# A change to a kernel

A Trainium2 kernel in Tile for eight cores. Each change is traced through the code before it is run; then its result is given, and at the end why.

## The inputs

From the reference program:

~~~python
D_MODEL = 2048
BATCH = 1
SEQ = 512
DEPTH = 2
CTX_LEN = 256
GRID_W = 64
D_MIX = D_MODEL
POOL_WIDTH = D_MIX // 4
POOL_WINDOWS = (2, 4, 8, 16)
POOL_GROUPS = 4
FNET_WIDTH = D_MIX // 4
FNET_HEADS = 4
MLA_HEADS = 8
QK_NOPE_DIM = 128
QK_ROPE_DIM = 64
QK_HEAD_DIM = QK_NOPE_DIM + QK_ROPE_DIM
V_HEAD_DIM = 128
MLA_WIDTH = MLA_HEADS * V_HEAD_DIM
Q_LORA_RANK = D_MODEL // 4
KV_LORA_RANK = D_MODEL // 4
N_FREQ_PER_AXIS = QK_ROPE_DIM // 4
ROPE_THETA = 10000.0
EPS = 1e-6
Q_BLOCK = 128
SM_SCALE = QK_HEAD_DIM ** -0.5
OFF_POOL = 0
OFF_POOL_GATE = OFF_POOL + POOL_WIDTH
OFF_FNET = OFF_POOL_GATE + POOL_WIDTH
OFF_FNET_GATE = OFF_FNET + FNET_WIDTH
OFF_CQ = OFF_FNET_GATE + FNET_WIDTH
OFF_CKV = OFF_CQ + Q_LORA_RANK
OFF_KROPE = OFF_CKV + KV_LORA_RANK
OFF_MLA_GATE = OFF_KROPE + QK_ROPE_DIM
D_IN = OFF_MLA_GATE + MLA_WIDTH
kernel_name = 'hybrid_pool_fnet_mla_diffusion_block'
_drawn_inputs = setup_float32
def setup_float32(seed: int = 0) -> dict:
    key = jax.random.key(0)
    ks = jax.random.split(key, 20)
    f32 = jnp.float32
    nrm = lambda k, shape, s: jax.random.normal(k, shape, f32) * s
    gpc = POOL_WIDTH // POOL_GROUPS
    gfc = FNET_WIDTH // FNET_HEADS
    return {
        'x': nrm(ks[0], (BATCH, SEQ, D_MODEL), 1.0),
        'c': nrm(ks[1], (BATCH, D_MODEL), 1.0),
        'ctx': nrm(ks[2], (BATCH, CTX_LEN, D_MODEL), 1.0),
        'c_ctx': nrm(ks[3], (D_MODEL,), 1.0),
        'norm_w': 1.0 + nrm(ks[4], (DEPTH, D_MODEL), 0.02),
        'w_ada': nrm(ks[5], (DEPTH, D_MODEL, 3 * D_MODEL), 0.5 * D_MODEL ** -0.5),
        'b_ada': nrm(ks[6], (DEPTH, 3 * D_MODEL), 0.02),
        'w_in': nrm(ks[7], (DEPTH, D_MODEL, D_IN), D_MODEL ** -0.5),
        'pool_w': nrm(ks[8], (DEPTH, POOL_GROUPS, gpc, gpc), gpc ** -0.5),
        'pool_scale': 1.0 + nrm(ks[9], (DEPTH, POOL_WIDTH), 0.1),
        'fnet_w': nrm(ks[10], (DEPTH, FNET_HEADS, gfc, gfc), gfc ** -0.5),
        'q_norm_w': 1.0 + nrm(ks[11], (DEPTH, Q_LORA_RANK), 0.02),
        'w_uq': nrm(ks[12], (DEPTH, Q_LORA_RANK, MLA_HEADS * QK_HEAD_DIM), Q_LORA_RANK ** -0.5),
        'kv_norm_w': 1.0 + nrm(ks[13], (DEPTH, KV_LORA_RANK), 0.02),
        'w_ukv': nrm(ks[14], (DEPTH, KV_LORA_RANK, MLA_HEADS * (QK_NOPE_DIM + V_HEAD_DIM)), KV_LORA_RANK ** -0.5),
        'q_head_norm_w': 1.0 + nrm(ks[15], (DEPTH, QK_HEAD_DIM), 0.02),
        'k_head_norm_w': 1.0 + nrm(ks[16], (DEPTH, QK_HEAD_DIM), 0.02),
        'w_out': nrm(ks[17], (DEPTH, D_MIX, D_MODEL), D_MIX ** -0.5),
    }
def setup_float32(seed=0):
    import zlib
    import numpy as np
    out = dict(_drawn_inputs(seed))
    spreads = {}
    factors = {'ctx': 8.0,
     'c_ctx': 3.013,
     'norm_w': 8.0,
     'b_ada': 4.193,
     'pool_scale': 4.31,
     'q_norm_w': 8.0,
     'w_uq': 4.451,
     'kv_norm_w': 8.0,
     'q_head_norm_w': 8.0,
     'k_head_norm_w': 8.0}
    for name, (base, spread) in spreads.items():
        noise = np.random.default_rng([zlib.crc32(name.encode()), seed]).standard_normal(out[name].shape)
        drawn = base * np.exp(spread * noise) if base else spread * noise
        out[name] = __import__('jax').numpy.asarray(drawn.astype(out[name].dtype))
    for name, factor in factors.items():
        out[name] = (out[name] * factor).astype(out[name].dtype)
    return out
def setup_inputs():
    return {k: jnp.asarray(v).astype(jnp.bfloat16) for k, v in setup_float32(0).items()}
~~~

## The kernel

This version passes the check below. Parts that the changes do not touch are left out, as marked.

~~~python
import math
import numpy as np
import concourse.bass as bass
from concourse import mybir
from concourse.libnrt import PhysicalAddress, get_dma_mask_from_physical, logical_to_physical_core_id
from concourse.kernels.custom_comms.operand import DstId, remote_transfer
F32 = mybir.dt.float32
F16 = mybir.dt.float16
U16 = mybir.dt.uint16
BF = mybir.dt.bfloat16
ACT = mybir.ActivationFunctionType
ALU = mybir.AluOpType
AX = mybir.AxisListType
ALLC = ("core_a", "core_b", "hbm")
QUAD = ("core_b", "hbm")
NX, NCTX, NT = 512, 256, 768
D = 2048
EPS = 1e-6
HS = 2.0 ** -8
QS = 2.0 ** -5
KS = 2.0 ** -4
CS = 2.0 ** -4
OFF_C, OFF_KR, OFF_MG = 2048, 3072, 3136
GROUP = [list(range(8))]
def input_shard_spec():
    return {
        "x": (None, None, ALLC),
        "ctx": (None, None, ALLC),
        "norm_w": (None, ALLC),
        "pool_w": (None, QUAD, None, None),
        "pool_scale": (None, QUAD),
        "fnet_w": (None, QUAD, None, None),
        "w_uq": (None, None, ALLC),
        "w_ukv": (None, None, ALLC),
        "w_out": (None, None, ALLC),
    }
# ... lines 37 to 94 left out
def kernel(tc, ins, outs):
# ... lines 96 to 103 left out
    V, S, P = nc.vector, nc.scalar, nc.tensor
    SYNC = mybir.DependencyInfo(mybir.DependencyClass.Sync, mybir.DependencyReason.DATA)
    queue = []
    def after(a, b):
        tc.add_manual_dep(a.ins, b.ins.name, SYNC, reason="pace the loads")
    def ld(out, in_, paced=True, start=None):
        d = nc.sync.dma_start(out=out, in_=in_)
        if start is not None:
            after(d, start)
        if paced:
            if len(queue) >= 2:
                after(d, queue[-2])
            queue.append(d)
        return d
    with tc.sbuf_pool(name="const", bufs=1) as cp, \
# ... lines 119 to 124 left out
        def bank(dt=F32):
            return pp.tile([128, 512 if dt == F32 else 1024], dt, name="bank", tag="bank")
        def exchange(dst, src, pat, stream):
            with tc.collective(replica_groups=GROUP, shared_outs=[dst], sems=1, stream=stream) as cc:
                (recv,) = cc.sems
                inc = cc.remote_dma_broadcast_einops(dst, src, remote_sem=recv, repeat=pat)
                cc.wait_inc(recv, inc, acquire=[dst])
        def const_col(v, name):
            t = cp.tile([128, 1], F32, name=name)
            V.memset(t[:], v)
            return t[:, 0:1]
        rows = cp.tile([32, 128], BF, name="rows")
        S.dma_start(out=rows[0:16, :], in_=ins["c"].rearrange("b (k p) -> (b k) p", p=128))
        S.dma_start(out=rows[16:32, :], in_=ins["c_ctx"].rearrange("(k p) -> k p", p=128))
        def ada_rows(l):
            t = cp.tile([4, 256], BF, name=f"arows{l}")
            eng = nc.sync if l else S
            eng.dma_start(out=t[3:4, :], in_=ins["norm_w"][l:l + 1, :])
            eng.dma_start(out=t[0:3, :], in_=ins["b_ada"][l].rearrange("(k x) -> k x", k=3)[:, bass.ds(pid * 256, 256)])
            return t
        ident = cp.tile([128, 128], F16, name="ident")
        ld(ident[:], tab["ident"][:], False)
        x_sb = tp.tile([128, 6, 256], BF, name="x_sb", tag="e")
# ... lines 148 to 151 left out
        def load_ada(l, t, g, paced=True, start=None):
            src = ins["w_ada"][l].rearrange("(k p) (g x) -> p k g x", p=128, g=3)
            ld(t[:, :, g * 256:(g + 1) * 256], src[:, :, g, bass.ds(pid * 256, 256)], paced, start)
        wada0 = wp.tile([128, 16, 768], BF, name="wada", tag="wada")
        load_ada(0, wada0, 1, False)
        load_ada(0, wada0, 0, False)
        rows2 = cp.tile([26, 128], BF, name="rows2")
        V.memset(rows2[:], 0.0)
        def row_loads():
            for b, name in ((0, "q_norm_w"), (8, "kv_norm_w")):
                ld(rows2[b:b + 8, :], ins[name].rearrange("l (d p) -> (l d) p", p=128), False)
            for b, name in ((16, "q_head_norm_w"), (18, "k_head_norm_w")):
                ld(rows2[b:b + 2, :], ins[name][:, 0:128], False)
                ld(rows2[b + 4:b + 6, 0:64], ins[name][:, 128:192], False)
            ld(rows2[24:26, :], ins["pool_scale"][:, :], False)
        win = [wp.tile([128, 16, 640], BF, name="win0", tag="win"), None]
        PART = {"c": 0, "u": 128, "g": 256, "m": 384}
        def load_win(l, part, paced=True, start=None):
            t = win[l]
            src = ins["w_in"][l].rearrange("(k p) j -> p k j", p=128)
            off = {"c": pid * 128 + OFF_C, "u": off_u, "g": off_u + 512, "m": pid * 128 + OFF_MG}
            if part != "k":
                o = PART[part]
                ld(t[:, :, o:o + 128], src[:, :, bass.ds(off[part], 128)], paced, start)
            else:
                ld(t[:, :, 512:576], src[:, :, OFF_KR:OFF_KR + 64], paced, start)
        def swap_rotary(l, behind):
            kr = win[l][:, :, 512:576].rearrange("p k (h b j) -> p k h b j", h=2, b=2)
            ro = win[l][:, :, 576:640].rearrange("p k (h b j) -> p k h b j", h=2, b=2)
            for h in range(2):
                for b in range(2):
                    after(V.tensor_copy(out=ro[:, :, h, b, :], in_=kr[:, :, h, 1 - b, :]), behind)
        def load_mix(l):
            uq = wp.tile([128, 4, 192], BF, name="uq", tag="uq")
            ld(uq[:], ins["w_uq"][l].rearrange("(k p) j -> p k j", p=128))
            ukv = wp.tile([128, 4, 256], BF, name="ukv", tag="ukv")
            ld(ukv[:], ins["w_ukv"][l].rearrange("(k p) j -> p k j", p=128))
            pw = wp.tile([128, 2, 128], BF, name="pw", tag="pw")
            ld(pw[:, 0, :], ins["pool_w"][l, 0])
            ld(pw[:, 1, :], ins["fnet_w"][l, 0])
            return uq, ukv, pw
        def load_wout(l, start=None):
            t = wp.tile([128, 16, 256], BF, name="wout", tag="wout")
            ld(t[:], ins["w_out"][l].rearrange("(k p) j -> p k j", p=128), True, start)
            return t
        load_win(0, "c", False)
        row_loads()
        arows1 = ada_rows(1)
# ... lines 200 to 205 left out
        ones_bf = cp.tile([128, 128], BF, name="ones_bf")
        V.memset(ones_bf[:], 1.0)
        fill_bf = cp.tile([128, 512], BF, name="fill_bf")
        V.memset(fill_bf[:], 0.0)
        ident_bf = cp.tile([128, 128], BF, name="ident_bf")
        V.tensor_copy(out=ident_bf[:], in_=ident[:])
        ident_f = cp.tile([128, 128], F32, name="ident_f")
        V.tensor_copy(out=ident_f[:], in_=ident[:])
        ps = bank(BF)
        P.transpose(ps[:, 0:32], rows[0:32, :], ident_bf[0:32, 0:32])
        ccol = cp.tile([128, 32], F32, name="ccol")
        V.tensor_copy(out=ccol[:], in_=ps[:, 0:32])
        sc = cp.tile([128, 16, 2], F16, name="sc")
        e32 = cp.tile([128, 32], F32, name="e32")
        V.tensor_scalar(out=e32[:], in0=ccol[:], scalar1=-44.0, scalar2=None, op0=ALU.max)
        S.activation(e32[:], e32[:], ACT.Exp, scale=-1.0)
        V.tensor_scalar(out=e32[:], in0=e32[:], scalar1=1.0, scalar2=None, op0=ALU.add)
        V.reciprocal(e32[:], e32[:])
        V.tensor_tensor(out=sc[:].rearrange("p k v -> p v k"),
                        in0=ccol[:].rearrange("p (v k) -> p v k", v=2),
                        in1=e32[:].rearrange("p (v k) -> p v k", v=2), op=ALU.mult)
        xT = ap.tile([128, 2, NT], BF, name="xT")
        for d in range(2):
            ps = bank(BF)
            for t in range(6):
                P.transpose(ps[:, t * 128:(t + 1) * 128], x_sb[:, t, d * 128:(d + 1) * 128], ident_bf[:])
            V.tensor_copy(out=xT[:, d, :], in_=ps[:, 0:768])
        def ada_cols(src, l):
            ps = bank(BF)
            for d in range(2):
                P.transpose(ps[:, 4 * d:4 * d + 4], src[:, d * 128:(d + 1) * 128], ident_bf[0:4, 0:4])
            t = cp.tile([128, 8], F32, name=f"acols{l}")
            V.tensor_copy(out=t[:].rearrange("p (k d) -> p d k", d=2),
                          in_=ps[:, 0:8].rearrange("p (d k) -> p d k", d=2))
            return t
        def ada(w, groups, modc, acols):
            ps = bank()
            for g in groups:
                for k in range(16):
                    P.matmul(ps[:, 2 * g:2 * g + 2], w[:, k, g * 128:(g + 1) * 128], sc[:, k, :],
                             start=(k == 0), stop=(k == 15))
            if callable(acols):
                acols = acols()
            for g in groups:
                V.tensor_scalar(out=modc[:, g, :], in0=ps[:, 2 * g:2 * g + 2], scalar1=acols[:, g:g + 1],
                                scalar2=None, op0=ALU.add)
            return acols
        def scale_cols(modc, acol, acols):
            for d in range(2):
                V.tensor_scalar(out=acol[:, d, :], in0=modc[:, 2 + d, :], scalar1=1.0,
                                scalar2=acols[:, 6 + d:7 + d], op0=ALU.add, op1=ALU.mult)
            V.tensor_scalar(out=acol[:], in0=acol[:], scalar1=HS, scalar2=None, op0=ALU.mult)
        def gate_cols(modc, gcol):
            V.tensor_scalar(out=gcol[:], in0=modc[:, 4:6, :], scalar1=1.0 / CS, scalar2=None, op0=ALU.mult)
        def tok(i):
            return slice(256 * i, 256 * i + 256)
        def token_sums(parts, dst):
            ps = bank()
            for t in range(2):
                for j, sq in enumerate(parts):
                    P.matmul(ps[:, t:t + 1], sq[:, t * 128:(t + 1) * 128], ones_bf[:, 0:1],
                             start=(j == 0), stop=(j == len(parts) - 1))
            return V.tensor_copy(out=dst, in_=ps[:, 0:2])
        def h_squares(i, xsrc):
            parts = []
            for d in range(2):
                sq = tp.tile([128, 256], BF, name=f"sqx{d}", bufs=2)
                S.activation(sq[:], xsrc[:, d, tok(i)], ACT.Square)
                parts.append(sq)
            hs = tp.tile([128, 520], F16, name="hs", bufs=3)
            token_sums(parts, hs[:, 516:520].bitcast(F32))
            return hs
        def h_send(l, i, xsrc, hs):
            modc, acol, _ = mods[l]
            v = 1 if i == 0 else 0
            for d in range(2):
                V.tensor_scalar(out=hs[:, d * 258:d * 258 + 256], in0=xsrc[:, d, tok(i)],
                                scalar1=acol[:, d, v:v + 1], scalar2=None, op0=ALU.mult)
            V.tensor_copy(out=hs[:, 0:516].rearrange("p (d f) -> p d f", d=2)[:, :, 256:258], in_=modc[:, 0:2, :])
            H = ap.tile([128, 8, 520], F16, name="H", tag=f"H{i}")
            exchange(H[:].bitcast(U16), hs[:].bitcast(U16), "R p f -> S p R f", f"h{i}")
            return H
        def spread(col, dst, scale, bias):
            ps = bank()
            for t in range(2):
                P.matmul(ps[:, t * 128:(t + 1) * 128], col[:, t:t + 1].to_broadcast([128, 128]), ident_f[:],
                         start=True, stop=True)
            S.activation(dst, ps[:, 0:256], ACT.Ln, scale=scale, bias=c_eps)
            if bias is None:
                S.activation(dst, dst, ACT.Exp, scale=-0.5)
            else:
                S.activation(dst, dst, ACT.Exp, scale=-0.5, bias=bias)
        def make_rstd(L, i):
            col = tp.tile([128, 2], F32, name="rcol", bufs=2)
            V.tensor_reduce(out=col[:], in_=L.H[i][:, :, 516:520].bitcast(F32).rearrange("p r t -> p t r"),
                            op=ALU.add, axis=AX.X)
            spread(col, L.rstd[:, tok(i)], 1.0 / D, c_lnh)
        def warm(ps, n):
            for _ in range(n):
                P.matmul(ps[:, 0:512], ones_bf[:], fill_bf[:], start=True, stop=True)
        mods = [(cp.tile([128, 6, 2], F32, name=f"modc{l}"), cp.tile([128, 2, 2], F32, name=f"acol{l}"),
                 cp.tile([128, 2, 2], F32, name=f"gcol{l}")) for l in range(2)]
        hs0 = [h_squares(i, xT) for i in range(3)]
        acols0 = ada(wada0, (2, 3), mods[0][0], lambda: ada_cols(arows0, 0))
        scale_cols(mods[0][0], mods[0][1], acols0)
        ada(wada0, (0, 1), mods[0][0], acols0)
        H0s = [h_send(0, i, xT, hs0[i]) for i in range(3)]
        cols = cp.tile([128, 26], F32, name="cols")
        def wide_cols(behind):
            ps = bank(BF)
            P.transpose(ps[:, 0:26], rows2[0:26, :], ident_bf[0:26, 0:26])
            after(V.tensor_copy(out=cols[:], in_=ps[:, 0:26]), behind)
        def prep_small(l, pw, behind):
            colh = tp.tile([64, 2], F16, name="colh")
            after(V.tensor_copy(out=colh[:, 0:1], in_=cols[0:64, 20 + l:21 + l]), behind)
            V.tensor_copy(out=colh[:, 1:2], in_=cols[0:64, 22 + l:23 + l])
            pwh = tp.tile([128, 2, 128], F16, name="pwh")
            after(V.tensor_copy(out=pwh[:], in_=pw[:]), behind)
            ps = bank()
            P.matmul(ps[:, 0:2], perm, colh[:], start=True, stop=True)
            wr = cp.tile([128, 2], F32, name=f"wr{l}")
            V.tensor_copy(out=wr[:], in_=ps[:, 0:2])
            rk = wp.tile([128, 96], F16, name="ropekw", tag="ropekw", bufs=2)
            V.tensor_scalar(out=rk[:], in0=ropek[:], scalar1=wr[:, 1:2], scalar2=KS, op0=ALU.mult, op1=ALU.mult)
            wkq = cp.tile([128, 1], F32, name=f"wkq{l}")
            V.tensor_tensor(out=wkq[:], in0=cols[:, 16 + l:17 + l], in1=cols[:, 18 + l:19 + l], op=ALU.mult)
            scol = cp.tile([128, 1], F32, name=f"scol{l}")
            V.scalar_tensor_tensor(out=scol[:], in0=cols[:, 24 + l:25 + l], scalar=mask[:, 0:1], in1=mask[:, 1:2],
                                   op0=ALU.mult, op1=ALU.add)
            rq = wp.tile([128, 768], F16, name="ropeq", tag="ropeq", bufs=2)
            V.tensor_scalar(out=rq[:], in0=rope, scalar1=wr[:, 0:1], scalar2=None, op0=ALU.mult)
            return rq, rk, wkq, pwh, scol
        def prep_mix(l, pwh):
            ps = bank()
            P.matmul(ps[:, 0:128], chan[:, 0, :], pwh[:, 0, :], start=True, stop=False)
            P.matmul(ps[:, 0:128], chan[:, 1, :], pwh[:, 1, :], start=False, stop=True)
            P.matmul(ps[:, 128:256], chan[:, 2, :], pwh[:, 1, :], start=True, stop=True)
            rm = wp.tile([128, 256], F16, name="rm", tag="rm", bufs=2)
            V.tensor_copy(out=rm[:], in_=ps[:, 0:256])
            return rm
        def prep_big(l, uq, ukv, behind):
            wq = wp.tile([128, 4, 256], F16, name="wq", tag="wq", bufs=2)
            wkv = wp.tile([128, 4, 256], F16, name="wkv", tag="wkv", bufs=2)
            for k in range(4):
                after(V.tensor_scalar(out=wkv[:, k, :], in0=ukv[:, k, :], scalar2=None, op0=ALU.mult,
                                      scalar1=cols[:, 8 + 4 * l + k:9 + 4 * l + k]), behind)
            for k in range(4):
                after(V.tensor_scalar(out=wq[:, k, 0:192], in0=uq[:, k, :], scalar1=cols[:, 4 * l + k:4 * l + k + 1],
                                      scalar2=QS, op0=ALU.mult, op1=ALU.mult), behind)
            s5 = wq[:, :, 128:192].rearrange("p k (h b j) -> p k h b j", h=2, b=2)
            d5 = wq[:, :, 192:256].rearrange("p k (h b j) -> p k h b j", h=2, b=2)
            for h in range(2):
                V.tensor_copy(out=d5[:, :, h, 0, :], in_=s5[:, :, h, 1, :])
                V.tensor_copy(out=d5[:, :, h, 1, :], in_=s5[:, :, h, 0, :])
            return wq, wkv
        class Layer:
            pass
        def start_layer(l, H, xT):
            L = Layer()
            L.l, L.H, L.xT = l, H, xT
            L.full = l == 0
            L.w = win[l]
            L.b = 13 * l
            L.rstd = ap.tile([128, NT], F32, name="rstd", tag="rstd")
            L.bias = {}
            L.C = [None] * 3
            L.CM = [None] * 3
            L.qsc = [None] * 3
            L.tops = {}
            L.zq = [None] * 3
            L.zcol = [None] * 3
            L.sbc = ap.tile([128, NT], F32, name="sbc", tag="sbc")
            L.uT = ap.tile([128, NT], F16, name="uT", tag="uT")
            L.qn = ap.tile([128, NT], F16, name="qn", tag="qn")
            L.qr = ap.tile([64, NT], F16, name="qr", tag="qr")
            L.kn = ap.tile([128, NT], F16, name="kn", tag="kn")
            L.kr = ap.tile([64, NT], F16, name="kr", tag="kr")
            L.vt = ap.tile([128, 6, 128], F16, name="vt", tag="vt")
            L.mg = ap.tile([128, NT], F16, name="mg", tag="mg")
            L.gg = ap.tile([128, NT], F16, name="gg", tag="gg")
            L.KR = ap.tile([128, 8, 96], F16, name="KR", tag="KR")
            L.vv = ap.tile([128, 6, 256], F16, name="vv", tag="vv")
            L.CA, L.acc = {}, {}
            return L
        def project(L, part, chunks, hook=None):
            o = PART[part]
            two = len(chunks) == 2
            ps = pw2.tile([128, 1024], F32, name="wide", tag="wide") if two else bank()
# ... lines 394 to 403 left out
            if part not in L.bias:
                L.bias[part] = cp.tile([128, 2], F32, name=f"bc{part}{L.l}")
# ... lines 406 to 408 left out
        def scaled(L, ps, chunks):
            n = 256 * len(chunks)
            t = tp.tile([128, 512], F32, name="t", bufs=2)
            o = 256 * chunks[0]
            if len(chunks) == 2:
                V.tensor_tensor(out=t[:].rearrange("p (b f) -> p b f", b=2),
                                in0=ps[:].rearrange("p (b f) -> p b f", b=2)[:, :, 0:256],
                                in1=L.rstd[:, o:o + n].rearrange("p (b f) -> p b f", b=2), op=ALU.mult)
            else:
                V.tensor_tensor(out=t[:, 0:n], in0=ps[:, 0:n], in1=L.rstd[:, o:o + n], op=ALU.mult)
            return t, n, o
        def bcol(L, part, chunks):
            v = 1 if chunks[0] == 0 else 0
            return L.bias[part][:, v:v + 1]
        def latent_mm(L, i):
            return project(L, "c", [i])
        def latent_out(L, i, ps):
            t, n, o = scaled(L, ps, [i])
            bc = bcol(L, "c", [i])
            cs = tp.tile([128, 260], F16, name="cs", bufs=3)
            sq = tp.tile([128, 256], BF, name="sqc", bufs=2)
            S.activation(sq[:], t[:, 0:n], ACT.Square, bias=bc)
            S.activation(cs[:, 0:256], t[:, 0:n], ACT.Identity, bias=bc)
            return cs, sq
        def latent_send(L, i, cs, sq):
            L.sent = token_sums([sq], cs[:, 256:260].bitcast(F32))
            C = ap.tile([128, 8, 260], F16, name="C", tag=f"C{i}")
            exchange(C[:].bitcast(U16), cs[:].bitcast(U16), "R p f -> S p R f", f"c{i}")
            L.C[i] = C
        def rotary(L, rk):
            HK = tp.tile([128, 16, 98], F16, name="HK", tag="e")
            for i in range(3):
                after(V.tensor_copy(
                    out=HK[:, :, 32 * i:32 * i + 32].rearrange("p (r d) f -> p r d f", d=2),
                    in_=L.H[i][:, :, 0:516].rearrange("p r (d f) -> p r d f", d=2)[:, :, :, bass.ds(pid * 32, 32)]),
# ... lines 444 to 446 left out
            rsk = tp.tile([128, 96], F32, name="rsk")
            for i in range(3):
                after(V.tensor_copy(out=rsk[:, 32 * i:32 * i + 32], in_=L.rstd[:, bass.ds(pid * 32 + 256 * i, 32)]),
                      L.sent)
            ps = bank()
            for k in range(16):
                P.matmul(ps[:, 0:98], L.w[:, k, 512:640], HK[:, k, :], start=(k == 0), stop=(k == 15))
            bk = tp.tile([128, 2], F32, name="bk")
            V.tensor_copy(out=bk[:], in_=ps[:, 96:98])
            krp = tp.tile([128, 96], F32, name="krp")
            V.tensor_tensor(out=krp[:], in0=ps[:, 0:96], in1=rsk[:], op=ALU.mult)
            V.tensor_scalar(out=krp[:, 0:32], in0=krp[:, 0:32], scalar1=bk[:, 1:2], scalar2=None, op0=ALU.add)
            V.tensor_scalar(out=krp[:, 32:96], in0=krp[:, 32:96], scalar1=bk[:, 0:1], scalar2=None, op0=ALU.add)
            krw = tp.tile([128, 96], F16, name="krw")
            V.tensor_tensor(out=krw[:], in0=krp[:], in1=rk[:], op=ALU.mult)
            ks = tp.tile([128, 96], F16, name="ks")
            V.tensor_copy(out=ks[64:128, :], in_=krp[0:64, :])
            return krw, ks
        def rotary_fold(L, krw, ks):
            ps = bank()
            P.matmul(ps[0:64, 0:96], fold, krw[:], start=True, stop=True)
            V.tensor_copy(out=ks[0:64, :], in_=ps[0:64, 0:96])
            exchange(L.KR[:], ks[:], "R p f -> S p R f", "kr")
        def mixer_in(L, chunks, hook=None):
            ps = project(L, "u", chunks, hook)
            t, n, o = scaled(L, ps, chunks)
            S.activation(L.uT[:, o:o + n], t[:, 0:n], ACT.Identity, bias=bcol(L, "u", chunks))
        def gate(L, part, chunks, g, cs):
# ... lines 475 to 477 left out
            e = tp.tile([128, 512], F32, name="e", tag="e2")
            V.tensor_scalar(out=e[:, 0:n], in0=t[:, 0:n], scalar1=bc, scalar2=-44.0, op0=ALU.add, op1=ALU.max)
            S.activation(e[:, 0:n], e[:, 0:n], ACT.Exp, scale=-1.0)
            S.activation(e[:, 0:n], e[:, 0:n], ACT.Ln, bias=c_one)
# ... lines 482 to 485 left out
            V.scalar_tensor_tensor(out=g[:, o:o + n], in0=t[:, 0:n], scalar=bc, in1=e[:, 0:n],
                                   op0=ALU.add, op1=ALU.mult)
        def latent_norms(L):
            zc = tp.tile([128, 6], F32, name="zc")
            zq = cp.tile([128, 6], F32, name=f"zq{L.l}")
            for i in range(3):
                V.tensor_reduce(out=zc[:, 2 * i:2 * i + 2], op=ALU.add, axis=AX.X,
                                in_=L.C[i][:, 4:8, 256:260].bitcast(F32).rearrange("p r t -> p t r"))
            for i in range(3):
                spread(zc[:, 2 * i:2 * i + 2], L.sbc[:, tok(i)], 1.0 / 512, None)
            zcol = cp.tile([128, 6], F32, name=f"zcol{L.l}")
            S.activation(zcol[:], zc[:], ACT.Ln, scale=1.0 / 512, bias=c_eps)
            S.activation(zcol[:], zcol[:], ACT.Exp, scale=-0.5)
            for i in range(3):
                V.tensor_reduce(out=zq[:, 2 * i:2 * i + 2], op=ALU.add, axis=AX.X,
                                in_=L.C[i][:, 0:4, 256:260].bitcast(F32).rearrange("p r t -> p t r"))
            L.zcol, L.zq = zcol, zq
        def keys(L, i, wkv, wkq):
            skv = tp.tile([128, 256], BF, name="skv", bufs=2)
            S.activation(skv[64:128, :].rearrange("p (r f) -> p r f", r=8), L.KR[64:128, :, 32 * i:32 * i + 32],
                         ACT.Square)
            pk = bank()
            for k in range(4):
                P.matmul(pk[:, 0:256], wkv[:, k, 0:128], L.C[i][:, 4 + k, 0:256], start=(k == 0), stop=(k == 3))
            k1 = tp.tile([128, 256], F16, name="k1", bufs=3)
            V.tensor_tensor(out=k1[:], in0=pk[:, 0:256], in1=L.sbc[:, tok(i)], op=ALU.mult)
            s1 = tp.tile([128, 256], BF, name="s1", bufs=3)
            V.tensor_tensor(out=s1[:], in0=k1[:], in1=k1[:], op=ALU.mult)
            return k1, s1, skv
        def keys_norm(L, i, k1, s1, skv, wkq):
            pa = bank()
            P.matmul(pa[:, 0:256], ones_bf[:], s1[:], start=True, stop=False)
            P.matmul(pa[:, 0:256], ones_bf[64:128, :], skv[64:128, :], start=False, stop=True)
            rr = tp.tile([128, 256], F32, name="rr", bufs=2)
            S.activation(rr[:], pa[:, 0:256], ACT.Ln, scale=1.0 / 192, bias=c_eps)
            S.activation(rr[:], rr[:], ACT.Exp, scale=-0.5)
            V.scalar_tensor_tensor(out=L.kn[:, tok(i)], in0=k1[:], scalar=wkq[:, 0:1], in1=rr[:],
                                   op0=ALU.mult, op1=ALU.mult)
            V.scalar_tensor_tensor(out=L.kr[:, tok(i)].rearrange("p (r f) -> p r f", r=8),
                                   in0=L.KR[0:64, :, 32 * i:32 * i + 32], scalar=1.0 / KS,
                                   in1=rr[0:64, :].rearrange("p (r f) -> p r f", r=8), op0=ALU.mult, op1=ALU.mult)
        def values(L, i, wkv):
            ps = bank()
            for t in range(2):
                for k in range(4):
                    P.matmul(ps[:, t * 128:(t + 1) * 128], L.C[i][:, 4 + k, t * 128:(t + 1) * 128],
                             wkv[:, k, 128:256], start=(k == 0), stop=(k == 3))
            for t in range(2):
                S.activation(L.vt[:, 2 * i + t, :], ps[:, t * 128:(t + 1) * 128], ACT.Copy,
                             scale=L.zcol[:, 2 * i + t:2 * i + t + 1])
        def queries(L, i, wq, rq):
            ps = bank()
            for h in range(2):
                for k in range(4):
                    P.matmul(ps[:, 256 * h:256 * h + 256], wq[:, k, 128 * h:128 * h + 128], L.C[i][:, k, 0:256],
                             start=(k == 0), stop=(k == 3))
            s1 = tp.tile([128, 256], BF, name="s1", bufs=3)
            s2 = tp.tile([64, 256], BF, name="s2", bufs=2)
            S.activation(s1[:], ps[:, 0:256], ACT.Square)
            S.activation(s2[:], ps[0:64, 256:512], ACT.Square)
            qt = tp.tile([128, 256], F16, name="qt", bufs=2)
            V.tensor_tensor(out=qt[:], in0=ps[:, 256:512], in1=rq[:, tok(i)], op=ALU.mult)
            V.tensor_copy(out=L.qn[:, tok(i)], in_=ps[:, 0:256])
            return s1, s2, qt
        def queries_norm(L, i, s1, s2, qt):
            ps = bank()
            for t in range(2):
                P.matmul(ps[:, t:t + 1], s1[:, t * 128:(t + 1) * 128], ones_bf[:, 0:1], start=True, stop=False)
                P.matmul(ps[:, t:t + 1], s2[:, t * 128:(t + 1) * 128], ones_bf[0:64, 0:1], start=False, stop=True)
            pf = bank()
            P.matmul(pf[0:64, 0:256], fold, qt[:], start=True, stop=True)
            V.tensor_copy(out=L.qr[:, tok(i)], in_=pf[0:64, 0:256])
            qsc = cp.tile([128, 2], F32, name=f"qsc{L.l}{i}")
            V.scalar_tensor_tensor(out=qsc[:], in0=L.zq[:, 2 * i:2 * i + 2], scalar=192 * QS * QS * EPS / 512, in1=ps[:, 0:2],
                                   op0=ALU.mult, op1=ALU.add)
            S.activation(qsc[:], qsc[:], ACT.Ln, scale=1.0 / 192, bias=c_qeps)
            S.activation(qsc[:], qsc[:], ACT.Exp, scale=-0.5, bias=c_lnq)
            L.qsc[i] = qsc
        def att_scores(L, j):
            nk = 256 if j < 2 else 768
            q = slice(j * 128, j * 128 + 128)
            wt = pw2.tile([128, 1024], F32, name="wide", tag="wide")
            for o in range(0, nk, 512):
                n = min(512, nk - o)
                P.matmul(wt[:, o:o + n], L.qn[:, q], L.kn[:, o:o + n], start=True, stop=False)
                P.matmul(wt[:, o:o + n], L.qr[:, q], L.kr[:, o:o + n], start=False, stop=True)
            return wt, nk
        def att_max(L, j, wt, nk):
            mx = tp.tile([128, 4], F32, name="mx", bufs=4)
            red = V.tensor_reduce(out=mx[:, 0:1], in_=wt[:, 0:nk], op=ALU.max, axis=AX.X)
            sc = L.qsc[j // 2][:, j % 2:j % 2 + 1]
            neg = V.tensor_scalar(out=mx[:, 1:2], in0=mx[:, 0:1], scalar1=sc, scalar2=-1.0, op0=ALU.mult, op1=ALU.mult)
            L.tops[j] = red, neg
            return mx
        def att_exp(L, j, wt, nk, mx):
            sc = L.qsc[j // 2][:, j % 2:j % 2 + 1]
            pt = tp.tile([128, 768], F16, name="pt", bufs=3)
            S.activation(pt[:, 0:nk], wt[:, 0:nk], ACT.Exp, scale=sc, bias=mx[:, 1:2], accum_out=mx[:, 2:3])
            return pt
        def att_norm(pt, nk, mx):
            V.reciprocal(mx[:, 3:4], mx[:, 2:3])
            V.tensor_scalar(out=pt[:, 0:nk], in0=pt[:, 0:nk], scalar1=mx[:, 3:4], scalar2=None, op0=ALU.mult)
        def att_turn(pt, nk):
            ps = bank(F16)
            for k in range(nk // 128):
                P.transpose(ps[:, k * 128:(k + 1) * 128], pt[:, k * 128:(k + 1) * 128], ident[:])
            return ps
        def att_copy(ps, nk):
            PT = tp.tile([128, 768], F16, name="PT", bufs=2)
            S.activation(PT[:, 0:nk], ps[:, 0:nk], ACT.Copy)
            return PT
        def att_values(L, j, PT, nk):
            i, h = j // 2, j % 2
            ps = bank()
            for k in range(nk // 128):
                P.matmul(ps[:, 0:128], L.vt[:, k, :], PT[:, k * 128:(k + 1) * 128],
                         start=(k == 0), stop=(k == nk // 128 - 1))
            if h == 0:
                L.cm = tp.tile([128, 256], F16, name="cm", bufs=2)
            V.tensor_tensor(out=L.cm[:, h * 128:h * 128 + 128], in0=ps[:, 0:128],
                            in1=L.mg[:, j * 128:j * 128 + 128], op=ALU.mult)
            if h == 1:
                M = ap.tile([128, 8, 256], F16, name="CM", tag=f"C{i}")
                exchange(M[:], L.cm[:], "R p f -> S p R f", f"m{i}")
                L.CM[i] = M
        def attention(L, tiles, fill):
            n = len(tiles)
            wt, mx, pt, PT = {}, {}, {}, {}
            def scores(a):
                wt[a] = att_scores(L, tiles[a])
            def top(a):
                mx[a] = att_max(L, tiles[a], *wt[a])
            def expo(a):
                pt[a] = att_exp(L, tiles[a], *wt[a], mx[a])
            for a in range(min(2, n)):
                scores(a)
                top(a)
                expo(a)
            after(L.tops[tiles[1]][0], L.tops[tiles[0]][1])
            for f in fill.get(-1, ()):
                f()
            for a in range(n):
                nk = wt[a][1]
                ahead = a + 2 < n
                if ahead:
                    scores(a + 2)
                att_norm(pt[a], nk, mx[a])
                for f in fill.get("turn", ()) if a == n - 1 else ():
                    f()
                ps = att_turn(pt[a], nk)
                if ahead:
                    top(a + 2)
                PT[a] = att_copy(ps, nk)
                if ahead:
                    expo(a + 2)
                for f in fill.get(a, ()):
                    f()
                if a:
                    att_values(L, tiles[a - 1], PT[a - 1], wt[a - 1][1])
            for f in fill.get("end", ()):
                f()
            att_values(L, tiles[n - 1], PT[n - 1], wt[n - 1][1])
        def mix_channels(L, tiles, rm):
            for s in tiles[::2]:
                ps = bank()
                for j in range(2):
                    P.matmul(ps[:, j * 256:j * 256 + 256], L.uT[:, (s + j) * 128:(s + j + 1) * 128], rm[:],
                             start=True, stop=True)
                S.activation(L.vv[:, s:s + 2, :].rearrange("p s f -> p (s f)"), ps[:], ACT.Identity)
        def mix_tokens(L, seg, scol):
            lo, n = ((0, 256), (256, 512))[seg]
            ns = n // 128
            ps = bank()
            for a in range(2):
                for s in range(ns):
                    lm = lbig[:, a, s, :] if seg else lsm[:, a, s, :]
                    P.matmul(ps[:, 0:n], L.vv[:, lo // 128 + s, a * 128:(a + 1) * 128], lm,
                             start=(a == 0 and s == 0), stop=(a == 1 and s == ns - 1))
            ca = tp.tile([128, 512], F16, name="ca", bufs=2)
            V.scalar_tensor_tensor(out=ca[:, 0:n], in0=ps[:, 0:n], scalar=scol[:, 0:1],
                                   in1=L.gg[:, lo:lo + n], op0=ALU.mult, op1=ALU.mult)
            CA = ap.tile([128, 8, n], F16, name="CA", tag=f"CA{seg}")
            exchange(CA[:], ca[:, 0:n], "R p f -> S p R f", f"ca{seg}")
            L.CA[seg] = CA
        def gate_row():
            ps = bank()
            for d in range(2):
                P.matmul(ps[:, d * 128:(d + 1) * 128], mods[1][2][:, d, 0:1].to_broadcast([128, 128]), ident_f[:],
                         start=True, stop=True)
            grow = cp.tile([128, 256], BF, name="grow")
            V.tensor_copy(out=grow[:], in_=ps[:, 0:256])
            return grow
        def gated_wout(wo, grow):
            wg = wp.tile([128, 16, 256], BF, name="wg", tag="win")
            for q in range(4):
                nc.gpsimd.tensor_tensor(out=wg[:, 4 * q:4 * q + 4, :], in0=wo[:, 4 * q:4 * q + 4, :],
                                        in1=grow[:, None, :].to_broadcast([128, 4, 256]), op=ALU.mult)
            return wg
        def final_first(L, j, wg, xb):
            if j < 4:
                ps = bank()
            else:
                ps = pw2.tile([128, 1024], F32, name="wide", tag="wide")
            L.acc[j] = ps
            o = (j - 2) * 128
            for k in range(8):
                P.matmul(ps[:, 0:256], L.CA[1][:, k, o:o + 128], wg[:, k, :], start=(k == 0), stop=False)
            for d in range(2):
                P.matmul(ps[:, d * 128:(d + 1) * 128], xb[:, d, o:o + 128], ident_bf[:], start=False, stop=False)
        out_view = outs[0][0].rearrange("(t p) (r c) -> p r t c", p=128, r=8)
        def final_last(L, j, wg):
            ps = L.acc[j]
            o = (j % 2) * 128
            for k in range(8):
                P.matmul(ps[:, 0:256], L.CM[j // 2][:, k, o:o + 128], wg[:, 8 + k, :], start=False, stop=(k == 7))
            ot = tp.tile([128, 256], BF, name="ot", tag="hs" if j % 2 else "cs", bufs=3)
            V.tensor_copy(out=ot[:], in_=ps[:, 0:256])
            S.dma_start(out=out_view[:, 0, j - 2], in_=ot[:])
            return ot
        def deliver(ots):
            OT = [ap.tile([128, 7, 256], BF, name="OT", tag=t) for t in ("CA0", "H0", "H1", "H2")]
            with tc.collective(replica_groups=GROUP, shared_outs=[t[:] for t in OT], sems=4, stream="out") as cc:
                for arm in tc.SwitchCoreId([mybir.EngineType.Pool, mybir.EngineType.SP]):
                    rank = arm.logical % 8
                    base = arm.logical - rank
                    phys = [logical_to_physical_core_id(base + r, arm.node_id_4, trn_type="TRN2") for r in range(8)]
                    mask = [get_dma_mask_from_physical(p, phys[0]) for p in phys]
                    to = DstId(rid=arm.pa.rid, pnc=PhysicalAddress.from_phys(phys[0], node_id=arm.node_id_4).pnc)
                    for t in range(4 if rank else 0):
                        cc.remote_dma_fused([remote_transfer(
                            dst_ids=[to], dma_engine_mask=mask[rank], remote_sem=cc.sems[t].sem,
                            src=ots[t][:], dst=OT[t][:, rank - 1, :])])
                    if rank == 0:
                        cc.wait_entry_barrier(synchronizes=[OT[0][:]])
                        for t in range(4):
                            cc.wait_inc(cc.sems[t], sum(m.bit_count() for m in mask[1:]), acquire=[OT[t][:]])
                            nc.sync.dma_start(out=out_view[:, 1:8, t], in_=OT[t][:])
        def out_first(L, i, wo, wide=False):
            acc = L.acc[i] = []
            seg, o = (0, 0) if i == 0 else (1, 256 * (i - 1))
            wt = pw2.tile([128, 1024], F32, name="wide", tag="wide") if wide else None
            for d in range(2):
                ps = wt[:, 512 * d:512 * d + 512] if wide else bank()
                for k in range(8):
                    P.matmul(ps[:, 0:256], wo[:, k, d * 128:(d + 1) * 128], L.CA[seg][:, k, o:o + 256],
                             start=(k == 0), stop=False)
                acc.append(ps)
        def out_last(L, i, wo, xdst, o):
            v = 1 if i == 0 else 0
            gcol = mods[L.l][2]
            for d in range(2):
                ps = L.acc[i][d]
                for k in range(8):
                    P.matmul(ps[:, 0:256], wo[:, 8 + k, d * 128:(d + 1) * 128], L.CM[i][:, k, :],
                             start=False, stop=(k == 7))
                V.scalar_tensor_tensor(out=xdst[:, d, o:o + 256], in0=ps[:, 0:256], scalar=gcol[:, d, v:v + 1],
                                       in1=L.xT[:, d, tok(i)], op0=ALU.mult, op1=ALU.add)
        def latents(L, loads=None):
            ps, st = {}, {}
            for i in range(3):
                ps[i] = latent_mm(L, i)
                if i == 0 and loads:
                    loads(L.first)
                make_rstd(L, i)
                if i:
                    latent_send(L, i - 1, *st[i - 1])
                st[i] = latent_out(L, i, ps[i])
            return lambda: latent_send(L, 2, *st[2])
        A = start_layer(0, H0s, xT)
        warm(bank(), 20)
        T = {}
        def early_loads(first):
# ... lines 758 to 760 left out
            com = T["com"] = cp.tile([128, 128 + 64 + 768], F16, name="com")
            ld(com[:], tab["com"][:], False, first)
            ropek = T["ropek"] = cp.tile([128, 96], F16, name="ropek")
            ld(ropek[:], tab["ropek"][bass.ds(pid, 1)].rearrange("o p j -> p (o j)"), False, first)
            mask = T["mask"] = cp.tile([128, 2], F32, name="mask")
            ld(mask[:], tab["mask"][bass.ds(pid, 1)].rearrange("o p j -> p (o j)"), False, first)
            chan = T["chan"] = cp.tile([128, 3, 128], F16, name="chan")
            ld(chan[:], tab["chan"][bass.ds(pid, 1)].rearrange("o p a j -> p (o a) j"), False, first)
            load_ada(0, wada0, 2)
            load_win(0, "m")
# ... lines 771 to 776 left out
        lbig = cp.tile([128, 2, 4, 512], F16, name="lbig")
        lsm = cp.tile([128, 2, 2, 256], F16, name="lsm")
        def m_gate(L, chunks):
            gate(L, "m", chunks, L.mg, True)
        def g_gate(L, chunks):
            gate(L, "g", chunks, L.gg, False)
        more = {}
        def next_ada():
            ada(wada0, (4, 5), mods[0][0], acols0)
            gate_cols(mods[0][0], mods[0][2])
            more["wada1"] = wp.tile([128, 16, 768], BF, name="wada", tag="wada")
            for g in (1, 0, 2):
                load_ada(1, more["wada1"], g)
            for a in range(2):
                ld(lbig[:, a], tab["big"][bass.ds(var, 1), a].rearrange("o (t p) j -> p (o t) j", p=128))
                ld(lsm[:, a], tab["small"][bass.ds(var, 1), a].rearrange("o (t p) j -> p (o t) j", p=128))
            more["wout0"] = load_wout(0)
        def ada1(groups):
            if "acols1" not in more:
                more["acols1"] = ada_cols(arows1, 1)
            ada(more["wada1"], groups, mods[1][0], more["acols1"])
        def loads1():
            ada1((2, 3))
            ada1((0, 1))
            ada1((4, 5))
            scale_cols(mods[1][0], mods[1][1], more["acols1"])
            gate_cols(mods[1][0], mods[1][2])
            win[1] = wp.tile([128, 16, 640], BF, name="win1", tag="wada")
            load_win(1, "c")
            more["mix"] = load_mix(1)
            for part in "kumg":
                load_win(1, part)
# ... lines 809 to 816 left out
        wq, wkv = prep_big(0, mix0[0], mix0[1], A.sent)
        rm = prep_mix(0, pwh)
        prep0 = wq, wkv, rq, wkq
        def kqv(L, pr, qchunks, fills):
            wq, wkv, rq, wkq = pr
            latent_norms(L)
            ks = [keys(L, i, wkv, wkq) for i in range(3)]
            fills[0]()
            for i in range(3):
                keys_norm(L, i, *ks[i], wkq)
                values(L, i, wkv)
            qs = []
            for n, i in enumerate(qchunks):
                qs.append((i, queries(L, i, wq, rq)))
                fills[n + 1]()
                if n:
                    queries_norm(L, qs[n - 1][0], *qs[n - 1][1])
            queries_norm(L, qs[-1][0], *qs[-1][1])
        kqv(A, prep0, [0, 1, 2], [lambda: (next_ada(), m_gate(A, [1, 2])), lambda: m_gate(A, [0]), lambda: None,
                                  lambda: mix_channels(A, [0, 1, 2, 3, 4, 5], rm)])
        g_gate(A, [1, 2])
        loads1()
        attention(A, [0, 1, 2, 3, 4, 5], {
            -1: [lambda: g_gate(A, [0])],
            0: [lambda: mix_tokens(A, 1, scol)],
            1: [lambda: mix_tokens(A, 0, scol)],
            4: [lambda: out_first(A, 0, more["wout0"])]})
        x1 = ap.tile([128, 2, NT], F32, name="x1")
        xb = ap.tile([128, 2, 512], BF, name="xb")
        H1s = []
        for i in range(3):
            if i < 2:
                out_first(A, i + 1, more["wout0"])
            out_last(A, i, more["wout0"], x1, 256 * i)
            hs = h_squares(i, x1)
            H1s.append(h_send(1, i, x1, hs))
            if i:
                S.activation(xb[:, :, 256 * (i - 1):256 * i], x1[:, :, tok(i)], ACT.Copy)
        B = start_layer(1, H1s, x1)
        rest = latents(B, lambda first: T.update(wout1=load_wout(1, first)))
        wout1 = T["wout1"]
        mixer_in(B, [1, 2], rest)
        swap_rotary(1, B.sent)
        rq, rk, wkq, pwh, scol = prep_small(1, more["mix"][2], B.sent)
        kk = rotary(B, rk)
        wq, wkv = prep_big(1, more["mix"][0], more["mix"][1], B.sent)
        m_gate(B, [1, 2])
        rotary_fold(B, *kk)
        wg = gated_wout(wout1, gate_row())
        rm = prep_mix(1, pwh)
        prep1 = wq, wkv, rq, wkq
        kqv(B, prep1, [1, 2], [lambda: g_gate(B, [1, 2]), lambda: mix_channels(B, [2, 3, 4, 5], rm),
                               lambda: mix_tokens(B, 1, scol)])
        attention(B, [2, 3, 4, 5], {-1: [lambda: final_first(B, 2, wg, xb), lambda: final_first(B, 3, wg, xb)],
                                   "turn": [lambda: final_first(B, 4, wg, xb)],
                                   "end": [lambda: final_first(B, 5, wg, xb)]})
        deliver([final_last(B, j, wg) for j in (2, 3, 4, 5)])
~~~

## The check

Each version is built for the chip and then run in the instruction-level simulator with its race detector on. The run must end, and the outputs must be finite and agree with the reference within bounds. A version can fail by a data race, a semaphore race, a deadlock, NaN or inf, wrong values, a read of memory that it has not written, or a refusal by the build. The simulator fills memory that was never written with NaN and refuses most reads of bytes that still belong to an earlier tile. Tile gives a tile its slot at its first write; tiles of one tag take their slots in the order in which the code first writes them, while other ready work may be reordered; a deadlock over slots is found when the kernel is built.

## Change 1, to the kernel above

~~~diff
--- before.py
+++ after.py
@@ -621,7 +621,8 @@
                 scores(a)
                 top(a)
                 expo(a)
-            after(L.tops[tiles[1]][0], L.tops[tiles[0]][1])
+            if n == 4:
+                after(L.tops[tiles[1]][0], L.tops[tiles[0]][1])
             for f in fill.get(-1, ()):
                 f()
             for a in range(n):
@@ -672,16 +673,19 @@
             for d in range(2):
                 P.matmul(ps[:, d * 128:(d + 1) * 128], mods[1][2][:, d, 0:1].to_broadcast([128, 128]), ident_f[:],
                          start=True, stop=True)
-            grow = cp.tile([128, 256], BF, name="grow")
+            grow = cp.tile([128, 256], F32, name="grow")
             V.tensor_copy(out=grow[:], in_=ps[:, 0:256])
             return grow
-        def gated_wout(wo, grow):
-            wg = wp.tile([128, 16, 256], BF, name="wg", tag="win")
-            for q in range(4):
-                nc.gpsimd.tensor_tensor(out=wg[:, 4 * q:4 * q + 4, :], in0=wo[:, 4 * q:4 * q + 4, :],
-                                        in1=grow[:, None, :].to_broadcast([128, 4, 256]), op=ALU.mult)
-            return wg
-        def final_first(L, j, wg, xb):
+        def residual(xb):
+            ps = bank(BF)
+            for j in range(4):
+                for d in range(2):
+                    P.transpose(ps[:, 256 * j + 128 * d:256 * j + 128 * d + 128], xb[:, d, j * 128:(j + 1) * 128],
+                                ident_bf[:])
+            xt = ap.tile([128, 4, 256], BF, name="xtok", tag="xtok")
+            S.activation(xt[:].rearrange("p j f -> p (j f)"), ps[:, 0:1024], ACT.Copy)
+            return xt
+        def final_first(L, j, wo):
             if j < 4:
                 ps = bank()
             else:
@@ -689,17 +693,16 @@
             L.acc[j] = ps
             o = (j - 2) * 128
             for k in range(8):
-                P.matmul(ps[:, 0:256], L.CA[1][:, k, o:o + 128], wg[:, k, :], start=(k == 0), stop=False)
-            for d in range(2):
-                P.matmul(ps[:, d * 128:(d + 1) * 128], xb[:, d, o:o + 128], ident_bf[:], start=False, stop=False)
+                P.matmul(ps[:, 0:256], L.CA[1][:, k, o:o + 128], wo[:, k, :], start=(k == 0), stop=False)
         out_view = outs[0][0].rearrange("(t p) (r c) -> p r t c", p=128, r=8)
-        def final_last(L, j, wg):
+        def final_last(L, j, wo, grow, xt):
             ps = L.acc[j]
             o = (j % 2) * 128
             for k in range(8):
-                P.matmul(ps[:, 0:256], L.CM[j // 2][:, k, o:o + 128], wg[:, 8 + k, :], start=False, stop=(k == 7))
+                P.matmul(ps[:, 0:256], L.CM[j // 2][:, k, o:o + 128], wo[:, 8 + k, :], start=False, stop=(k == 7))
             ot = tp.tile([128, 256], BF, name="ot", tag="hs" if j % 2 else "cs", bufs=3)
-            V.tensor_copy(out=ot[:], in_=ps[:, 0:256])
+            V.tensor_tensor(out=ot[:], in0=ps[:, 0:256], in1=grow[:], op=ALU.mult)
+            V.tensor_tensor(out=ot[:], in0=ot[:], in1=xt[:, j - 2, :], op=ALU.add)
             S.dma_start(out=out_view[:, 0, j - 2], in_=ot[:])
             return ot
         def deliver(ots):
@@ -862,12 +865,12 @@
         wq, wkv = prep_big(1, more["mix"][0], more["mix"][1], B.sent)
         m_gate(B, [1, 2])
         rotary_fold(B, *kk)
-        wg = gated_wout(wout1, gate_row())
         rm = prep_mix(1, pwh)
+        tail = {}
         prep1 = wq, wkv, rq, wkq
-        kqv(B, prep1, [1, 2], [lambda: g_gate(B, [1, 2]), lambda: mix_channels(B, [2, 3, 4, 5], rm),
+        kqv(B, prep1, [1, 2], [lambda: (g_gate(B, [1, 2]), tail.update(grow=gate_row(), xt=residual(xb))), lambda: mix_channels(B, [2, 3, 4, 5], rm),
                                lambda: mix_tokens(B, 1, scol)])
-        attention(B, [2, 3, 4, 5], {-1: [lambda: final_first(B, 2, wg, xb), lambda: final_first(B, 3, wg, xb)],
-                                   "turn": [lambda: final_first(B, 4, wg, xb)],
-                                   "end": [lambda: final_first(B, 5, wg, xb)]})
-        deliver([final_last(B, j, wg) for j in (2, 3, 4, 5)])
+        attention(B, [2, 3, 4, 5], {-1: [lambda: final_first(B, 2, wout1), lambda: final_first(B, 3, wout1)],
+                                   "turn": [lambda: final_first(B, 4, wout1)],
+                                   "end": [lambda: final_first(B, 5, wout1)]})
+        deliver([final_last(B, j, wout1, tail["grow"], tail["xt"]) for j in (2, 3, 4, 5)])
~~~

### Trace

1. Hunks in order.
 - `attention`: the edge `after(L.tops[tiles[1]][0], L.tops[tiles[0]][1])` is kept only for `n == 4`.
 - `gate_row`: `grow` goes from BF to F32 in `cp`.
 - `gated_wout` (tile `wg`, tag `"win"`, four Pool multiplies) is deleted. `residual` is added: one `bank(BF)`, eight transposes, and a new `ap` tag `"xtok"` `[128, 4, 256]` BF.
 - `final_first` reads `wo` and loses its two identity matmuls. `final_last` reads `wo`, multiplies by `grow` and adds `xt`.
 - Main body: `gate_row` and `residual` run in `kqv`'s `fills[0]`; results go through the dict `tail`.

2. Does the six-tile attention need the dropped edge for correctness? The edge makes the second tile's `tensor_reduce` wait for the first tile's `neg`. The two work on different `wide` tiles and different `mx` slots (`bufs=4`), so no bytes are shared. Tile still orders the matmuls before each reduce and each `neg` before its `S.activation`. The third `scores` takes the `wide` slot that `att_exp` of tile 0 releases, and that chain never needed the edge. Nothing incorrect follows; the effect is pacing.

3. Does the algebra hold? Before: PSUM = Σ CA·(wo·g) + Σ CM·(wo·g) + xbᵀ. Now PSUM = Σ CA·wo + Σ CM·wo, then `in1=grow[:]` multiplies by column, then `xt` is added. `grow` holds `mods[1][2]`, which is the gate over CS, broadcast on all 128 partitions, with channel d·128+p in column d·128+p. That matches the columns of `wo`. The product rounds to bf16 once before the add, a rounding of the output's own size.

4. Residual indices. For j=0, d=0 the transpose takes `xb[:, 0, 0:128]` into columns 0:128; j=1, d=1 takes `xb[:, 1, 128:256]` into 384:512; j=3, d=1 takes `xb[:, 1, 384:512]` into 896:1024. The last column ends at 2048 bytes, one bank. `xt[:, j - 2, :]` with j=2..5 reads rows 0..3, the same tokens as the old `o = (j - 2) * 128`. `xb` columns 0:256 and 256:512 are written in the H1 loop at i=1 and i=2, before any read. On write pairing, the Trainium skill's PSUM page says a 2-byte transpose writes whole words and each element lands in place for unit step and even runs; 128-element runs at multiples of 256 bytes qualify.

5. Accumulation flags. `final_first` starts at `k == 0` with `stop=False`; `final_last` continues with `start=False` and stops at `k == 7`. Tiles 2 and 3 hold one bank each, and 4 and 5 hold a `wide` tile, as before. The removed identity matmuls were middle members of the group, so neither the first nor the last member went away. The transposes clear bits only in their own bank, which is a separate live tile.

6. Operand rules. `V.tensor_tensor(out=ot[:], in0=ps[:, 0:256], in1=grow[:])` has one PSUM input, and `grow` is F32 in SBUF. The second op has `ot` and `xt` in SBUF, both starting at partition 0, and writes over its own `in0` at identical addresses. ScalarE reads bf16 PSUM at an aligned address and writes SBUF. Matmul takes F16 `CA` with BF `wo`, the pairing `out_first` already uses. None is illegal.

7. Slots and lifetimes. `wout1` now lives until the last `final_last`; no later tile uses tag `"wout"`. No `wg` takes `"win"`, so nothing waits on `win0` there. The two new banks in `fills[0]` come after three `pk` banks, whose readers (`k1`) need only `sbc`. The `grow` copy and the `xt` activation free them without needing a later bank. `grow` and `xt` are created in `fills[0]`, before `tail["grow"]` is read. No cycle of slots appears.

8. Space. Growth is 512 bytes in `grow` and 2048 in `xtok`; removing `wg` frees nothing, because `"win"` is sized by `win0`, 16·640·2 = 20480. Many tags are shared deliberately, so the sum per partition is formed, with 32-byte rounding and one buffer where none is stated (the pool lines are partly left out).
 - `wp`: wada 24576, win 20480, uq 1536, ukv 2048, pw 512, wout 8192, ropekw 384, ropeq 3072, rm 1024, wq 4096, wkv 4096. Sum 70016.
 - `ap` before: xT 3072, rstd and sbc 6144, seven F16 `[.., 768]` tags 10752, vt 1536, KR 1536, vv 3072, H0–H2 24960, C0–C2 12480, CA0 and CA1 12288, x1 6144, xb 2048. Sum 84032; after, 86080.

9. Sum continued.
 - `tp`: e 3136, sqx0 and sqx1 2048, hs 3·1056 = 3168, rcol 64, t 4096, cs 3·544 = 1632, sqc 1024, rsk 384, bk 32, krp 384, krw 192, ks 192, e2 2048, zc 32, skv 1024, k1 1536, s1 1536, rr 2048, s2 1024, qt 1024, mx 128, pt 4608, PT 3072, cm 1024, ca 2048, colh 32, pwh 512. Sum 38048.
 - `cp` before: lbig 8192, lsm 2048, com 1920, fill_bf 1024, the two arows 1024, chan 768, ident_f 512, grow 512, ident, ident_bf, ones_bf, rows and rows2 1280, ropek 192, ccol and e32 256, cols 128, sc 64, mask 32. The small ones: modc 128, acol and gcol 128, acols 64, five named constants 160, bc 256, wr, wkq and scol 192, zq and zcol 128, qsc 160. Sum 19168; after, 19680.

10. Against the limit. Before: 70016 + 84032 + 38048 + 19168 = 211264. After: 213824. The Trainium skill's SBUF page gives 224 KiB active less a 16 KiB descriptor scratch, about 208 KiB, which is 212992. The old total sits 1728 bytes below, consistent with a passing build; the new one is 832 above. Left-out lines (`project`, `gate`) can only add tiles. Without the 32-byte rounding the new total falls by about 1080 to near 212744, which would just fit, so the margin rests on the rounding and on how pools are laid out.

11. Weighing. Values, flags, lifetimes and operand rules close on printed lines. If space holds, the riskiest access is `in1=xt[:, j - 2, :]`, closed by the whole-tile write `S.activation(xt[:]...)` in `residual`. The one fault met is the 2560 added bytes in permanent tags with about 1.7 KiB free, which the build would meet before any simulation. The forecast is a refusal for lack of SBUF space, held with moderate confidence because the margin is small and the pool lines are partly unseen.

Verdict before the run: the build refuses it (chance of passing: 42 in 100).

### Result

The version was refused by the build.

~~~text
ValueError: Not enough space for pool "tmp" with 37.15625 kb per partition, max_allocated=0 in MemoryType.SB. There was 36.15625 kb per partition left
Pool allocated at kernel.py:138
~~~

## Trying a fix

Steps 8 to 10 found this fault. The message's 37.15625 kb for "tmp" is the 38048 bytes summed for `tp` in step 9; 36.15625 kb left means 1024 bytes short. Sharing the dead `xb` slot returns 2048; a BF `grow` only 512.

~~~diff
--- before.py
+++ after.py
@@ -683,5 +683,5 @@
                     P.transpose(ps[:, 256 * j + 128 * d:256 * j + 128 * d + 128], xb[:, d, j * 128:(j + 1) * 128],
                                 ident_bf[:])
-            xt = ap.tile([128, 4, 256], BF, name="xtok", tag="xtok")
+            xt = ap.tile([128, 4, 256], BF, name="xtok", tag="xb")
             S.activation(xt[:].rearrange("p j f -> p (j f)"), ps[:, 0:1024], ACT.Copy)
             return xt
~~~

Both tiles take 2048 bytes per partition, so "tmp" should fit with 1024 bytes over. After the change only the eight transposes read `xb`, and the `S.activation` that first writes `xt` already needs all of them, so the shared slot adds no cycle. `ot` shows that a tag defaults to the tile's name. What remains is a fault the refusal hid, in the order of PSUM banks or in the values; the trace's checks make that unlikely. Chance of passing: 85 in 100.

The patched version passed the check.

The patch cures the fault: the pools now fit and the check passes, though no chip ran the patched version. It gives up neither a part of the change nor an overlap, since the copy into `xt` already needed the transposes that end the use of `xb`. Tag `"sbc"`, 3072 bytes, last read in layer 1 by `keys`, looks like another place, untested. The pass also bears out the forecast that an unnamed tag is the tile's name.

## Why change 1 failed

The rule comes from the message: a pool is refused when its bytes per partition exceed what is left. The change adds nothing to "tmp"; it is refused because other pools grew, by 2560 bytes. Before the change 2560 − 1024 = 1536 bytes were spare, and that protected these lines. `wg` had cost nothing beneath `win0` in tag `"win"`, so deleting it returned nothing.

On a chip. The build refuses this version, so no program exists and nothing reaches a chip.

The trace in hindsight. Steps 8 to 10 decided it. Step 10 is false in two margins: "sits 1728 bytes below" is 1536, and "832 above" is 1024. Step 11 repeats the first as "about 1.7 KiB free", where 1.5 KiB is right. The 192 bytes between them are in no printed tile; left-out lines, which step 10 said could add tiles, may hold part of them, and the page's 208 KiB is only approximate.

The result settles the doubt about rounding: 38048 includes it. Step 2 on the `wide` slots and step 7 on banks rest on left-out pool sizes; the patched version contradicts neither. The run of the patched version met no second fault, and the trace named none.

To carry over. When a change replaces a tile in a shared tag by one under a new tag, count the new tag in full and credit the old one only if it set the slot's size.
